# A change to a kernel

A Trainium2 kernel in raw Bass. Each change is traced through the code before it is run; then its result is given, and at the end why.

## The inputs

From the reference program:

~~~python
D_MODEL = 1024
BATCH = 1
SEQ = 512
DEPTH = 2
N_A_LAYERS = DEPTH // 2
N_B_LAYERS = DEPTH - N_A_LAYERS
LRU_WIDTH = D_MODEL * 3 // 2
LRU_BLOCKS = 16
LRU_BLOCK_W = LRU_WIDTH // LRU_BLOCKS
CONV_WIDTH = 4
LRU_C = 8.0
N_Q_HEADS = 16
N_KV_HEADS = 2
GROUP = N_Q_HEADS // N_KV_HEADS
HEAD_DIM = 64
ATT_WIDTH = N_Q_HEADS * HEAD_DIM
WINDOW = 128
BLOCK = 128
EPS = 1e-6
DEPTH_2 = 1
GRID_W = 64
A_HEADS = D_MODEL // (2 * HEAD_DIM)
A_KV_HEADS = A_HEADS // 4
A_WINDOW = 128
A_BLOCK = 128
B_HEADS = D_MODEL // (2 * HEAD_DIM)
B_KH_MAX = 8
B_KW = 16
D_FF = 4 * D_MODEL
A_WIDTH = A_HEADS * HEAD_DIM
A_KV_WIDTH = A_KV_HEADS * HEAD_DIM
B_WIDTH = B_HEADS * HEAD_DIM
IN_WIDTH = A_WIDTH + 2 * A_KV_WIDTH + 3 * B_WIDTH + 2 * D_MODEL
_drawn_inputs = setup_inputs
def setup_inputs(seed=0):
    out = dict(first_inputs(seed))
    for name, value in second_inputs(seed + 1).items():
        if name != "x":
            out[name + "_2"] = value
    return out
def setup_inputs(seed=0):
    import zlib
    import numpy as np
    out = dict(_drawn_inputs(seed))
    spreads = {}
    factors = {'a_norm_g': 5.0,
     'a_gate_r_b': 8.0,
     'a_gate_i_b': 8.0,
     'kv_norm_g': 8.0,
     'k_norm_g': 8.0,
     'b_norm_g': 8.0,
     'q_norm_g': 8.0,
     'sinks': 27.527,
     'norm_mix_2': 8.0,
     'b_gate_2': 200.0,
     'sink_2': 8.0,
     'rpb_2': 43.338,
     'norm_mlp_2': 25.368,
     'norm_final_2': 22.863}
    for name, (base, spread) in spreads.items():
        noise = np.random.default_rng([zlib.crc32(name.encode()), seed]).standard_normal(out[name].shape)
        drawn = base * np.exp(spread * noise) if base else spread * noise
        out[name] = __import__('jax').numpy.asarray(drawn.astype(out[name].dtype))
    for name, factor in factors.items():
        out[name] = (out[name] * factor).astype(out[name].dtype)
    return out
~~~

## The kernel

This version passes the check below. Parts that the changes do not touch are left out, as marked.

~~~python
import concourse.bass as bass
from concourse import mybir
from contextlib import ExitStack
import numpy as np
F = mybir.dt.float32
R = mybir.dt.float32r
ACT = mybir.ActivationFunctionType
ALU = mybir.AluOpType
S = 512
D = 1024
KD = 8
# ... lines 12 to 17 stand in the diff
ROUNDS = 4
BIG = 1.0e30
LOG_AND_EXP = "natural_log_exp_and_others"
EXP_AND_TANH = "exp_and_others"
ORDER = (1, 0, 2)
CHUNKS = [3 * g + m for g in range(4) for m in ORDER]
PAR = {}
PAR_N = 0
for _n, _w in [("a_g", 8), ("kv_g", 8), ("b_g", 8), ("mix_g", 8), ("mlp_g", 8), ("fin_g", 8), ("cw", 48), ("cb", 12),
               ("br", 12), ("bi", 12), ("lam", 12), ("bg", 16), ("gq", 1), ("gk", 1), ("sinks", 16), ("sink2", 8)]:
# ... lines 28 to 37 left out
HBR, HBI, PL4, NL4, HBG, NSK, NSK2, GQ8, TMP = 0, 12, 24, 36, 48, 64, 80, 88, 96
# ... lines 39 to 42 left out
ADDS_TO = {"P1": "11", "P5": "22", "P6": "12", "P3": "12", "P7": "22", "P2": "11", "P4": "21"}
# ... lines 44 to 47 left out
    def wait_ge(self, sem, value):
        if self.had.get(id(sem), 0) < value:
            self.had[id(sem)] = value
            self.e.wait_ge(sem, value)
def merge(lanes):
    heads = []
    for n, lane in enumerate(lanes):
        tick = next(lane, None)
        if tick is not None:
            heads.append((tick, n, lane))
    while heads:
        first = min(heads, key=lambda h: (h[0], h[1]))
        heads.remove(first)
        tick = next(first[2], None)
        if tick is not None:
            heads.append((max(tick, first[0]), first[1], first[2]))
class Chunks:
# ... lines 65 to 71 stand in the diff
        b = self.at % self.ring
        self.at = b + 1
        self.bank[name], self.before[name], self.user[b] = b, self.user.get(b), name
    def take_in(self, name, b):
        self.bank[name], self.before[name], self.user[b] = b, self.user.get(b), name
    def run(self, name, k0, k1, k):
        for i in range(k0, k1):
            self.tiles.append((name, i, i == k - 1))
        if k1 == k:
# ... lines 81 to 90 stand in the diff
            for s in range(2):
                self.bank["dn", r, p, s] = REGION[p][s]
        for n, p in enumerate(PARTS):
            kk = PARTS[:n].count(p)
# ... lines 95 to 97 left out
            self.unit(("form", r, p, kk), 4)
        if r == ROUNDS - 1:
            t = len(self.tiles)
            self.down_unit(r, "P4", 0, [(s, k) for s in range(2) for k in range(KH)])
            for i in range(8):
                self.unit_of.append((len(self.units) + i // 2 % 2, 2 * (i // 4) + i % 2))
            self.units += [(("form", r, "P4", 0), t, t + 5), (("form", r, "P4", 1), t + 2, t + 7)]
    def down_unit(self, r, p, kk, steps):
        for s, k in steps:
# ... lines 107 to 109 left out
            self.tiles.append((name, k, k == KH - 1))
            if k == KH - 1:
                self.end[name] = len(self.tiles) - 1
                self.n_dve += 1
                self.added[name] = self.last_add.get((ADDS_TO[p], s), 0)
# ... lines 115 to 134 stand in the diff
        for name in names:
            self.run(name, 0, ks, k)
        for name in names:
            self.run(name, ks, k, k)
    def one(self, name, k):
        self.take(name)
# ... lines 141 to 145 left out
def gemm_plan():
    ch = Chunks()
    for g in range(4):
# ... lines 149 to 153 left out
        if g == 0:
            for c in range(3):
                ch.take(("conv", c))
            for k in range(KD):
                for c in range(3):
                    ch.run(("conv", c), k, k + 1, KD)
        else:
            for c in range(3 * g, 3 * g + 3):
                ch.one(("conv", c), KD)
        if g == 2:
            ch.take_in(("wa", 1), 6)
        if g > 1:
            ch.run(("wa", 1), 3 * g - 6, 3 * g - 3, 12)
# ... lines 167 to 172 stand in the diff
        ch.run(("wa", j), 0 if j > 1 else 6, 9, 12)
    for j in range(6):
# ... lines 175 to 180 stand in the diff
        ch.one(("bq", c), KD)
    ch.one(("kv", 1), KD)
    ch.ring = 2
    for c in range(4, 16):
        ch.one(("bq", c), KD)
    ch.ring = 3
    ch.group([("wb", j) for j in range(3)], KD, 4)
    ch.ring = 7
    for j in range(3, KD):
        ch.one(("wb", j), KD)
    ch.ring = 3
# ... lines 192 to 207 left out
    ch.ring = 7
# ... lines 209 to 228 left out
def build(nc, xT, wst, par, cst, nbias, wdn, fin, out):
    ctx = ExitStack()
    with ctx:
# ... lines 232 to 237 left out
        ch = gemm_plan()
        n_tiles = len(ch.tiles)
        n_units = len(ch.units)
        ring = [v for v, u in enumerate(ch.units) if u[0][0] == "ring"]
# ... lines 242 to 244 left out
        end = ch.end
# ... lines 246 to 263 left out
        bank = [ctx.enter_context(nc.psum_tensor(f"ps{i}", [128, 512], F))[:, :] for i in range(8)]
        SB, TB, PV, NB = (3, 4), (5, 6), 7, 7
# ... lines 266 to 272 left out
        gu_a, th_a, trr = (sb(n, [128, S], F, ph)[:, :] for n in ("gu", "th", "trr"))
        tii = [sb(f"tii{i}", [128, S], F, ph)[:, :] for i in range(2)]
# ... lines 275 to 339 left out
        warm_done, tile_done, nb_done = (sem(n) for n in ("warm_done", "tile_done", "nb_done"))
# ... lines 341 to 345 left out
        exp_lam, ci_done, xsh_done, th_done, gate_read, a_done, t_done, q2_done, c_done, yh_done = (
# ... lines 347 to 377 left out
        def drvc(a, b):
            return drv[:, a:b]
        ident = C_("ident")
        lo, hi = slice(0, 64), slice(64, 128)
# ... lines 382 to 395 left out
        ev_at, last = {}, 0.0
# ... lines 397 to 407 left out
        def wait_bank(q, name):
            p = ch.before[name]
            if p is None:
                return
            if p[0] == "vt":
                q.wait_ge(v_done, V_NO[p])
            elif p[0] in ("gr", "gi"):
                q.wait_ge(gate_read, ch.frees[p][1])
            else:
                q.wait_ge(ev_done, ev_no(p))
        def unit_free(q, v):
            if v >= NHL:
                q.wait_ge(tile_done, ch.units[v - NHL][2] + 1)
# ... lines 421 to 425 left out
        def form_there(q, r, p, kk):
# ... lines 427 to 430 left out
            else:
                b, done = {"P5": (t14, t1_done), "P6": (b11, t2_done), "P7": (b12, t3_done), "P4": (t14, t4_done)}[p]
                q.wait_ge(done, n)
# ... lines 434 to 454 left out
        for m, job in enumerate(jobs):
            first = {"s": 0, "w": 16, "n": 24}[job["kind"]]
# ... lines 457 to 477 left out
        for kind in SETS:
# ... lines 479 to 485 left out
        def p_tile(m, i):
            ring = Pt1 if jobs[m]["kind"] == "s" else Pt2
            x = 4 * (m - jobs[m]["first"]) + i if jobs[m]["kind"] == "s" else 4 * (m - 16) + i
            return ring[x % len(ring)], len(ring)
        def t_tile(m, kb):
            ring = PT1 if jobs[m]["kind"] == "s" else PT2
# ... lines 492 to 505 left out
        def keys(job):
            return slice(job["k0"] * 128, (job["k0"] + job["nk"]) * 128)
        NORM_AT = [22.0, A_END + 13.2, B_END + 9.8, C_END + 9.8, 4000.0]
        SPLIT = 5
        X_AT = [-8.0, -5.0, 1.0, 1.5, 8.0, 8.5, 9.0, 9.5]
        SQ_AT = [-2.0, -1.0, 6.0, 7.0, 10.0, 11.0, 12.0, 13.0]
        UNIT_AT = {1: 4.0, 2: 8.7, 3: 16.0, 4: 23.0}
# ... lines 513 to 534 stand in the diff
            return ev_at[HEAD_CHUNKS[i]]
        def sum_tick(i):
            return head_tick(i) + (5.2 if i == 0 else 3.6 if i == 4 else 4.6 if i < SPLIT else 5.0)
        def head_bank(i):
# ... lines 539 to 545 stand in the diff
            g, m = c // 3, c % 3
            return ev_at["silu", c + 3] + 0.3 if g < 3 else root_tick(g) + 3.5 + 3.5 * m
        def y_tick(c):
            done = [step_at["prod", m, jobs[m]["nk"] - 1] for m in (7, 15)]
            return max(ev_at["bq", 8 + c] + 2.4, done[c // 4] + 1.4 + (1.1 if c > 3 else 6.0) * (c % 4))
# ... lines 551 to 565 left out
        def _(e):
# ... lines 567 to 579 left out
            def downs():
                for r in range(ROUNDS):
                    for n, (b, quarter, kk) in enumerate([(b11, 11, 0), (b12, 12, 0), (b11, 11, 1), (b12, 12, 1),
# ... lines 583 to 586 left out
                        else:
                            q.wait_ge(tile_done, C_END)
# ... lines 589 to 609 left out
            def biases():
                for h in range(8):
# ... lines 612 to 615 left out
                    q.wait_ge(tile_done, B_END)
                    e.dma_start(bst[h % 4][:, :, :], nbias[h]).then_inc(bias_in[h % 4], 16)
            def swaps():
                yield head_tick(0) + 9.3
                q.wait_ge(qn_done, 1)
                e.dma_start(ke[1][lo, :], qu[0][hi, :]).then_inc(swap_in, 16)
                e.dma_start(ke[0][hi, :], qu[0][lo, :]).then_inc(swap_in, 16)
                yield ev_at["z", 4] + 2.0
                q.wait_ge(ev_done, ev_no(("z", 4)))
                e.dma_start(kea[lo, 1, :], gu_c[0][hi, :]).then_inc(swap_in, 16)
                e.dma_start(kea[hi, 0, :], gu_c[0][lo, :]).then_inc(swap_in, 16)
# ... lines 627 to 637 left out
        def _(e):
            q = Stream(e)
            def x_ready(s, k):
                q.wait_ge(xh_done, 8 * s + k + 1)
                q.wait_ge(xl_done, 8 * s + k + 1)
                return xgh[:, k, :], xgl[:, k, :]
            def conv_there(c):
# ... lines 645 to 667 stand in the diff
                if kind in ("conv", "silu"):
                    return x_ready(0, k)
                if kind in ("gr", "gi"):
                    return conv_there(name[1])
# ... lines 672 to 700 left out
            def down_tile(name, k, high, low, stop):
# ... lines 702 to 708 left out
                e.matmul(o, a, high, start=(k == 0 and not on), stop=False, skip_group_check=on)
                e.matmul(o, a, low, start=False, stop=False, skip_group_check=on)
                e.matmul(o, b, high, start=False, stop=stop, skip_group_check=on).then_inc(tile_done, 1)
            def gemm():
# ... lines 713 to 719 stand in the diff
                        if name[0] == "wb" and ch.bank[name] == 2:
                            q.wait_ge(qn_done, 9)
                        if name[0] == "pb" and ch.bank[name] > 2:
                            q.wait_ge(ol_done, 8)
                    q.wait_ge(hi_done, 1 if t < 3 else u + 2)
                    q.wait_ge(lo_done, 1 if t < 3 else u + 2)
                    if name[0] == "dn":
                        if k == 0 and name[1] == 0:
                            q.wait_ge(xtok_done, 4)
                            q.wait_ge(xd_done, 4)
                        half = slice(512 * (k % 2), 512 * (k % 2) + 512)
                        down_tile(name, k, wh_t[:, u % NHL, half], wl_t[:, u % NHL, half], stop)
# ... lines 732 to 739 stand in the diff
                        q.wait_ge(xh_done, 1)
                        e.matmul(o, high, xgh[:, 0, :], start=True, stop=False)
                        e.matmul(o, low, xgh[:, 0, :], start=False, stop=False)
                        q.wait_ge(xl_done, 1)
                        e.matmul(o, high, xgl[:, 0, :], start=False, stop=False).then_inc(tile_done, 1)
                        continue
                    a, b = moving(name, k)
                    e.matmul(o, high, a, start=(k == 0), stop=False)
                    e.matmul(o, high, b, start=False, stop=False)
                    e.matmul(o, low, a, start=False, stop=stop).then_inc(tile_done, 1)
# ... lines 750 to 768 left out
            def turn_x():
                for s in range(2):
# ... lines 771 to 774 left out
                    for n in (s, 2 + s):
                        for j in range(KD):
                            done = e.transpose(bank[2 * (n // 2) + j // 4][:, blk(j % 4)], xt[:, j, blk(n)], ident)
                        done.then_inc(xturn_done, 1)
            def warm_up():
                yield -60
                q.wait_ge(zero_in, 1)
                for n in (S, S, S // 2):
                    done = e.matmul(bank[6][:, 0:n], ssq[:, 0:128], ssq[:, 0:n], start=True, stop=True)
                done.then_inc(warm_done, 1)
# ... lines 785 to 800 left out
            def turn_v(name, src, tick, o):
# ... lines 802 to 807 left out
                for n in range(NBLK):
                    done = e.transpose(o[:, blk(n)], src[:, blk(n)], ident)
                done.then_inc(vturn_done, 1)
            def scores(kind):
                for m in range(*SETS[kind][:2]):
                    job = jobs[m]
                    for i in (0, 2):
# ... lines 815 to 818 left out
                        for p, r in ((0, lo), (1, hi)):
                            if kind == "s":
# ... lines 821 to 824 left out
                                own, seen = q1[r, 4 * g + a, blk(job["n"])], ke[g][r, keys(job)]
                            elif kind == "w":
# ... lines 827 to 829 left out
                                own, seen = qa[r, a, blk(job["n"])], kea[r, job["g"], keys(job)]
                            else:
# ... lines 832 to 835 left out
                                own = qb[r, c, blk(a)]
# ... lines 837 to 840 left out
                            e.matmul(score_place(m, i + p), own, seen, start=True, stop=True).then_inc(score_done, 1)
            def turns(kind):
                for m in range(*SETS[kind][:2]):
                    job = jobs[m]
                    for kb in range(job["nk"]):
# ... lines 846 to 852 left out
                        for i in range(4):
                            q.wait_ge(nrm_done, 4 * m + i + 1)
                            done = e.transpose(bank[TB[t % 2]][:, blk(i)], p_tile(m, i)[0][:, blk(kb)], ident)
                        done.then_inc(turn_done, 1)
            def prods(kind):
                for m in range(*SETS[kind][:2]):
                    job = jobs[m]
                    half = job["half"]
                    for kb in range(job["nk"]):
# ... lines 862 to 872 left out
                        first, final = kb == 0 and half == 0, kb == job["nk"] - 1 and half == 1
                        if kind == "n":
                            for i in range(2):
                                a = 2 * half + i
                                for p, r in ((0, lo), (1, hi)):
                                    h = 2 * job["c"] + p
                                    done = e.matmul(grid_block(bank[PV][r, :], a), Vb[:, key_block(a, kb), 64 * h:64 * h + 64],
                                                    src[:, blk(2 * i + p)], start=first and i == 0, stop=final and i == 1)
                        else:
                            v = V1 if kind == "s" else Va
                            g = job["g"]
                            for p, r in ((0, lo), (1, hi)):
                                done = e.matmul(bank[PV][r, 256 * half:256 * half + 256], v[:, job["k0"] + kb, 64 * g:64 * g + 64],
                                                src.rearrange("p (c h t) -> p c h t", c=2, h=2)[:, :, p, :], start=first, stop=final)
                        done.then_inc(prod_done, 1)
# ... lines 888 to 896 left out
        def _(e):
# ... lines 898 to 919 left out
            def first_high():
                for k in range(KD):
# ... lines 922 to 924 left out
                    e.activation(xgh[:, k, :], xt[:, k, :], ACT.Copy, scale=P_("a_g", k)).then_inc(xh_done, 1)
# ... lines 926 to 935 left out
            def norm(s):
# ... lines 937 to 939 left out
                if s:
                    q.wait_ge(ev_done, ev_no([("silu", 11), ("bq", 15), ("z", 33)][s - 1]))
                e.activation(rstd, bank[NB], ACT.Ln, bias=C_("eps", 0)).then_inc(ln_done, 1)
                q.wait_ge(ln_done, s + 1)
                e.activation(rstd, rstd, ACT.Exp, scale=-0.5).then_inc(rstd_done, 1)
            def copy_x():
                for s in range(2):
                    for n, h in ((s, 1), (2 + s, 0)):
                        yield UP_AT[0] + (17.5, 27.5)[s] + n // 2
                        q.wait_ge(xturn_done, 2 * s + n // 2 + 1)
                        q.wait_ge(tile_done, C_END)
                        e.activation(xtok[:, n, 512 * h:512 * h + 512], bank[2 * (n // 2) + h], ACT.Copy).then_inc(xtok_done, 1)
            def row_norms():
                for i, n in enumerate((2, 3, 0, 1)):
# ... lines 954 to 959 left out
                    e.activation(stat[:, 1, n:n + 1], stat[:, 0, n:n + 1], ACT.Identity, scale=1.0 / D, bias=C_("eps", 0)).then_inc(half_var, 1)
                for i, n in enumerate((2, 3, 0, 1)):
# ... lines 962 to 968 left out
                    e.activation(stat[:, 3, n:n + 1], stat[:, 2, n:n + 1], ACT.Ln, scale=1.0 / D, bias=stat[:, 1, n:n + 1]).then_inc(row_ln, 1)
                    q.wait_ge(row_ln, i + 1)
                    e.activation(stat[:, 3, 4 + n:5 + n], stat[:, 3, n:n + 1], ACT.Exp, scale=-0.5).then_inc(row_rstd, 1)
                    if n == 1:
                        q.wait_ge(row_rstd, i + 1)
                        q.wait_ge(gain_done, i + 1)
                        e.activation(xtok[:, n, 512:1024], xtok[:, n, 512:1024], ACT.Copy, scale=stat[:, 3, 4 + n:5 + n]).then_inc(out_act, 1)
            def conv(c):
                yield ev_at["conv", c] + 0.8
                q.wait_ge(ev_done, ev_no(("conv", c)))
                q.wait_ge(scan_done, c - 5)
                e.activation(xs[c % 6], ub[c % 2][:, 3:3 + S], ACT.Identity, scale=P_("cw", 36 + c),
                             bias=P_("cb", c)).then_inc(ci_done, 1)
                yield ev_at["conv", c] + 5.0
                q.wait_ge(conv_done[c % 2], 3 * (c // 2) + 3)
                if c >= 4:
                    q.wait_ge(tile_done, end["gi", 3 * ((c - 4) // 3) + 2] + 1)
                e.activation(xsh_t[:, c % 4, :], xs[c % 6], ACT.Copy).then_inc(xsh_done, 1)
            def silu(c):
                yield ev_at["silu", c] + 0.8
                q.wait_ge(ev_done, ev_no(("silu", c)))
                q.wait_ge(silu_done, c)
                e.activation(th_a, gu_a, ACT.Tanh, scale=0.5).then_inc(th_done, 1)
            def gate(c):
                yield gate_tick(c)
                q.wait_ge(drv_done, 24)
# ... lines 995 to 1007 stand in the diff
                q.wait_ge(yl_done, c - 2)
                e.activation(cc[c % 3], trr, ACT.Tanh, scale=drvc(PL4 + c, PL4 + c + 1), bias=drvc(PL4 + c, PL4 + c + 1)).then_inc(t_done, 1)
                yield gate_tick(c) + 3.0
# ... lines 1011 to 1013 left out
            def roots(g):
                yield root_tick(g)
                for c in range(3 * g, 3 * g + 3):
                    q.wait_ge(c2_done, c + 1)
                    e.activation(cc[c % 3], cc[c % 3], ACT.Sqrt, scale=0.25).then_inc(c_done, 1)
# ... lines 1019 to 1022 left out
            def splits(s, j):
# ... lines 1024 to 1027 left out
                if s == 1:
                    q.wait_ge(yl_done, 12)
                    e.activation(y2h[:, j, :], xt[:, j, :], ACT.Copy, scale=P_("kv_g", j)).then_inc(kvh_done, 1)
                q.wait_ge(tile_done, (0, A_X, B_X, C_X)[s])
                e.activation(xgh[:, j, :], xt[:, j, :], ACT.Copy, scale=P_(("", "b_g", "mix_g", "mlp_g")[s], j)).then_inc(xh_done, 1)
# ... lines 1033 to 1059 left out
            def norm_high(s):
                yield NORM_AT[s] - 2.2
                q.wait_ge(sum_done, 4 + 8 * s)
                q.wait_ge(tile_done, (A_END, B_END, C_END)[s - 1])
# ... lines 1064 to 1068 left out
            def head_roots():
                for i in range(9):
                    yield sum_tick(i) + 1.2
                    q.wait_ge(hsum_done, i + 1)
                    e.activation(sq[i % 2], head_bank(i), ACT.Ln, bias=C_("eps", 0)).then_inc(hln_done, 1)
                    q.wait_ge(hln_done, i + 1)
                    e.activation(head_bank(i), sq[i % 2], ACT.Exp, scale=-0.5).then_inc(hrq_done, 1)
                yield sum_tick(8) + 1.3
                e.preload_act_table_set(EXP_AND_TANH)
            def copy_v(n, dst, src, tick):
                yield tick
                q.wait_ge(vturn_done, n)
                q.wait_ge(tile_done, A_END if n == 1 else B_END)
                e.activation(dst, src.rearrange("p (n c) -> p n c", n=NBLK), ACT.Copy).then_inc(v_done, 1)
            def silu_b(c):
# ... lines 1084 to 1086 left out
                e.activation(th_b[c % 2], gu_b[c % 2], ACT.Tanh, scale=0.5).then_inc(th_done, 1)
            def y_high(c):
                yield y_tick(c) + 1.0
                q.wait_ge(y2_done, c + 1)
                q.wait_ge(tile_done, end["kv", 1] + 1)
# ... lines 1092 to 1109 left out
            def turn_copies(kind):
                for m in range(*SETS[kind][:2]):
                    for kb in range(jobs[m]["nk"]):
                        t = jobs[m]["t0"] + kb
                        if t % 2:
                            yield step_at["turn", m, kb] + 0.2
                            o, ring = t_tile(m, kb)
                            q.wait_ge(turn_done, t + 1)
                            q.wait_ge(prod_done, t - ring + 1)
# ... lines 1119 to 1132 left out
            def eighth():
                yield NORM_AT[2] + 8.0
                q.wait_ge(rstd_done, 3)
                q.wait_ge(tile_done, B_END)
                e.activation(rstd8, rstd, ACT.Copy, scale=0.125).then_inc(rstd8_done, 1)
            def gates_c():
                for m in range(16):
# ... lines 1140 to 1145 left out
                    e.activation(th_c[m % 2], gu_c[m % 2], ACT.Tanh, scale=0.5, bias=drvc(HBG + m, HBG + m + 1)).then_inc(gt_done, 1)
            def merged_high():
                for j in range(KD):
# ... lines 1149 to 1151 left out
                    e.activation(mh[:, j, :], mg[:, j, :], ACT.Copy, scale=0.5).then_inc(mh_done, 1)
            def ups(r, c):
                n, pair = 2 * KH * r + c, KH * r + c // 2
# ... lines 1155 to 1157 left out
                if pair > 1:
                    q.wait_ge(fh_done, form_no_((pair - 2) // KH, (pair - 2) % KH, "S"))
                    q.wait_ge(fl_done, form_no_((pair - 2) // KH, (pair - 2) % KH, "S"))
                q.wait_ge(tile_done, C_END)
                e.activation(fa[:, pair % 2, 2 * (c % 2):2 * (c % 2) + 2, :], rl[c % 2].rearrange("p (h t) -> p h t", h=2),
                             ACT.Square).then_inc(fsq_done, 1)
                if c == 2 * KH - 2:
                    yield ev_at[name] + 2.0
                    q.wait_ge(fsq_done, n + 1)
                    e.activation(fh[:, KH - 1, 0, :], fa[:, pair % 2, 1, :], ACT.Copy).then_inc(fh_done, 1)
                if c % 2:
                    yield ev_at[name] + 2.0
                    q.wait_ge(fsq_done, n + 1)
                    if r:
                        q.wait_ge(tile_done, DN_END[r - 1])
                    f0 = 1 if c == 2 * KH - 1 else 0
                    e.activation(fh[:, c // 2, f0:3, :], fa[:, pair % 2, 1 + f0:4, :], ACT.Copy).then_inc(fh_done, 1)
                    yield ev_at[name] + 4.4
                    q.wait_ge(fs_done, 4 * pair + 4)
# ... lines 1177 to 1192 left out
        def _(e):
# ... lines 1194 to 1224 left out
            def derive():
                yield -3.0
                q.wait_ge(par_in, 16)
                for o, src in ((HBR, "br"), (HBI, "bi"), (HBG, "bg")):
                    w = PAR[src][1] - PAR[src][0]
                    e.tensor_scalar(drvc(o, o + w), P_(src), 0.5, None, ALU.mult, ALU.bypass).then_inc(drv_done, 1)
                for o, src in ((NSK, "sinks"), (NSK2, "sink2")):
                    w = PAR[src][1] - PAR[src][0]
                    e.tensor_scalar(drvc(o, o + w), P_(src), -1.0, None, ALU.mult, ALU.bypass).then_inc(drv_done, 1)
# ... lines 1234 to 1239 left out
                e.tensor_scalar(drvc(GQ8, GQ8 + 8), C_("qs1"), P_("gq"), None, ALU.mult, ALU.bypass).then_inc(drv_done, 1)
# ... lines 1241 to 1262 left out
                e.tensor_scalar(drvc(PL4, PL4 + 12), s_, 4.0, None, ALU.mult, ALU.bypass).then_inc(drv_done, 1)
                e.tensor_scalar(drvc(NL4, NL4 + 12), s_, -4.0, None, ALU.mult, ALU.bypass).then_inc(drv_done, 1)
            def scaled(name, o, stage):
                q.wait_ge(tile_done, end[name] + 1)
                q.wait_ge(rstd_done, stage + 1)
                e.tensor_tensor(o, bank[ch.bank[name]], rstd, ALU.mult).then_inc(ev_done, 1)
            def conv(c):
                u, x_ = ub[c % 2], xs[c % 6]
# ... lines 1271 to 1274 left out
                for k in range(3):
# ... lines 1276 to 1278 left out
                    q.wait_ge(ev_done, ev_no(("conv", c)))
                    e.scalar_tensor_tensor(x_, u[:, k:k + S], P_("cw", 12 * k + c), x_, ALU.mult, ALU.add).then_inc(conv_done[c % 2], 1)
# ... lines 1281 to 1283 left out
                if c >= 4:
                    q.wait_ge(tile_done, end["gi", 3 * ((c - 4) // 3) + 2] + 1)
                e.tensor_tensor(xsl_t[:, c % 4, :], x_, f32(xsh_t[:, c % 4, :]), ALU.subtract).then_inc(xsl_done, 1)
            def silu(c):
                yield ev_at["silu", c]
                q.wait_ge(silu_done, c)
                scaled(("silu", c), gu_a, 0)
                yield ev_at["silu", c] + 2.0
                q.wait_ge(th_done, c + 1)
                q.wait_ge(ev_done, ev_no(("silu", c)))
                q.wait_ge(y_done, c - 2)
# ... lines 1295 to 1301 stand in the diff
                q.wait_ge(t_done, c + 1)
                q.wait_ge(q2_done, c + 1)
                e.scalar_tensor_tensor(cc[c % 3], qq[c % 2], 1.0, cc[c % 3], ALU.add, ALU.mult).then_inc(c2_done, 1)
            def scan(c):
# ... lines 1306 to 1313 left out
            def add_x(name):
                j = name[-1]
                q.wait_ge(tile_done, end[name] + 1)
# ... lines 1317 to 1331 left out
            def heads():
                for i in range(9):
                    name = HEAD_CHUNKS[i]
                    yield ev_at[name]
                    q.wait_ge(tile_done, A_END)
                    scaled(name, HEAD_U[i], 1)
            def norm_low(s):
                yield NORM_AT[s] - 1.2
                q.wait_ge(nh_done, s)
                q.wait_ge(tile_done, (A_END, B_END, C_END)[s - 1])
# ... lines 1342 to 1361 left out
            def key_copies():
                yield head_tick(0) + 9.3
                q.wait_ge(qn_done, 1)
                e.tensor_copy(ke[0][lo, :], qu[0][lo, :]).then_inc(ke_done, 1)
                e.tensor_copy(ke[1][hi, :], qu[0][hi, :]).then_inc(ke_done, 1)
# ... lines 1367 to 1377 left out
            def y_mix(c):
# ... lines 1379 to 1385 left out
                q.wait_ge(tile_done, end["kv", 1] + 1)
                e.tensor_tensor(y2l[:, c, :], sgt[:, c, :], f32(y2h[:, c, :]), ALU.subtract).then_inc(y2l_done, 1)
            def biases(kind):
                for m in range(*SETS[kind][:2]):
                    job = jobs[m]
                    w = 128 * job["nk"]
                    for i in range(4):
# ... lines 1393 to 1396 left out
                        pa, ring = p_tile(m, i)
# ... lines 1398 to 1408 left out
                        if kind == "s":
                            h = head(job, i)
                            bias = D1 if job["n"] else D1[:, 128:256]
# ... lines 1412 to 1422 left out
                        if i % 2:
                            pair = 2 * m + i // 2
# ... lines 1425 to 1438 left out
                            q.wait_ge(es1_done, es_no(pair))
                            q.wait_ge(exp_done, x + 1)
                            e.tensor_tensor(es, es, stat_(m, 1, i - 1, i + 1), ALU.add).then_inc(es2_done, 1)
                            q.wait_ge(es2_done, es_no(pair))
# ... lines 1443 to 1446 left out
            def turn_copies(kind):
                for m in range(*SETS[kind][:2]):
                    for kb in range(jobs[m]["nk"]):
                        t = jobs[m]["t0"] + kb
                        if t % 2 == 0:
                            yield step_at["turn", m, kb] + 0.2
                            o, ring = t_tile(m, kb)
                            q.wait_ge(turn_done, t + 1)
                            q.wait_ge(prod_done, t - ring + 1)
# ... lines 1456 to 1551 left out
            def pairs(r, k):
                pair = KH * r + k
# ... lines 1554 to 1589 left out
            def downs(r, p, s):
# ... lines 1591 to 1596 left out
                x_ = acc_(ADDS_TO[p], s)
                e.tensor_tensor(x_, bank[ch.bank[name]], x_, ALU.add).then_inc(ev_done, 1)
            def row_outs():
                for i, n in enumerate((2, 3, 0, 1)):
# ... lines 1601 to 1603 left out
                    x_ = xtok[:, n, 0:512]
                    e.scalar_tensor_tensor(x_, x_, stat[:, 3, 4 + n:5 + n], sq[0], ALU.mult, ALU.mult).then_inc(out_dve, 1)
# ... lines 1606 to 1618 left out
        def _(e):
            q = Stream(e)
            def zeros():
                yield -50
                e.memset(ssq, 0.0).then_inc(zero_in, 1)
                for u in ub:
                    e.memset(u[:, 0:3], 0.0).then_inc(u0_done, 1)
# ... lines 1626 to 1666 left out
            def row_gains():
# ... lines 1668 to 1672 left out
                for i, n in enumerate((2, 3, 0)):
# ... lines 1674 to 1676 left out
                    x_ = xtok[:, n, 512:1024]
                    e.tensor_scalar(x_, x_, stat[:, 3, 4 + n:5 + n], 1.0, ALU.mult, ALU.mult).then_inc(out_pool, 1)
# ... lines 1679 to 1713 left out
def constants():
    c = np.zeros((128, CST_N), np.float32)
    def put(n, v):
        c[:, CST[n][0]:CST[n][1]] = v
# ... lines 1718 to 1729 left out
def tiles(w):
    k, m = w.shape
    return w.reshape(k // 128, 128, m // 128, 128).transpose(2, 0, 1, 3)
def weight_stream(a):
    order = []
    def add(t):
        order.extend(t.reshape(-1, 128, 128))
# ... lines 1737 to 1741 left out
    conv, gate = win[:12][CHUNKS], win[12:][CHUNKS]
    full = np.zeros((2, 4, 384, 384), np.float32)
    for n, name in enumerate(("a_gate_r_w", "a_gate_i_w")):
        for b in range(16):
            j = slice(96 * (b % 4), 96 * (b % 4) + 96)
            full[n, b // 4, j, j] = a[name][0, b]
    wo = tiles(a["a_w_out"][0])[:, CHUNKS]
    for g in range(4):
        if g > 1:
            add(wo[0, 3 * g - 6:3 * g - 3])
        if g == 0:
            add(conv[:3].transpose(1, 0, 2, 3))
        else:
            add(conv[3 * g:3 * g + 3])
# ... lines 1756 to 1775 stand in the diff
    kv, bq = tiles(a["w_kv"]), tiles(a["b_w_in"][0])
    add_seq(np.stack([kv[0], bq[0]]), 2, 7)
    add(bq[1:4])
    add(kv[1])
    add(bq[4:])
    add_seq(tiles(a["b_w_out"][0]), 3, 4)
    z = tiles(a["w_in_2"][0])
# ... lines 1783 to 1802 left out
def down_weights(w):
    w = w.reshape(ROUNDS, 2, 2, 2, 128, 2, 512)
    units = []
# ... lines 1806 to 1809 left out
def params(a):
    p = np.zeros((128, PAR_N), np.float32)
    def put(n, v):
        p[:, PAR[n][0]:PAR[n][1]] = v
    def cols(v):
        return v.reshape(-1, 128).T
    put("a_g", cols(a["a_norm_g"][0]))
    put("kv_g", cols(a["kv_norm_g"]))
    put("b_g", cols(a["b_norm_g"][0]))
    put("mix_g", cols(a["norm_mix_2"][0]))
    put("mlp_g", cols(a["norm_mlp_2"][0]))
    put("fin_g", cols(a["norm_final_2"]))
# ... lines 1822 to 1828 stand in the diff
    put("gk", np.concatenate([a["k_norm_g"]] * 2)[:, None])
    put("sinks", a["sinks"][0][None, :])
    put("sink2", a["sink_2"][0][None, :])
    return p
def neighbour_bias(rpb):
    r, c = np.arange(128) // 16, np.arange(128) % 16
    e_r, e_c = np.arange(128) // 16, np.where(c < 8, c, 48 + c)
    key = np.arange(256)
    kr, kc, kb = key % 128 // 16, key % 16, key // 128
    full = np.full((8, 128, 2, 256), -BIG, np.float32)
    for n, (qr, qc, ck) in enumerate(((r, 8 + c, 16 * kb + kc), (e_r, e_c, 48 * kb + kc))):
        dr, dc = kr[None, :] - qr[:, None] + 7, ck[None, :] - qc[:, None] + 15
        first = np.clip(qc - 8, 0, 48)[:, None]
# ... lines 1842 to 1865 left out
~~~

## The check

Each version is built for the chip and then run in the instruction-level simulator with its race detector on. The run must end, and the outputs must be finite and agree with the reference within bounds. A version can fail by a data race, a semaphore race, a deadlock, NaN or inf, wrong values, a read of memory that it has not written, or a refusal by the build. The simulator fills memory that was never written with NaN and refuses most reads of bytes that still belong to an earlier tile. The race detector takes semaphore waits and drains, with what follows from them, as order. Queue order serves between TensorE's matmuls and transposes, except in the row-tile case below; on another engine it does not order a compute instruction's write after an earlier compute instruction's read, whatever the distance. It also counts as data races, when nothing orders them, two engines on one PSUM bank and 32-partition quadrant, reads included; two matmuls from different row tiles of one tiling mode into one bank and quadrant; and two Pool instructions in which different Q7 cores both read or both write the same 16 partitions, the cores being counted from each operand's start partition. A wait on an engine's compute instruction covers its earlier compute instructions. Most reads of SBUF or PSUM bytes last written under another tensor's name are refused, padding included.

## Change 1, to the kernel above

~~~diff
--- before.py
+++ after.py
@@ -12,6 +12,7 @@
 LW = 1536
 NBLK = 4
 UT = 8
+SHORT = 4
 NRAW = 3
 NHL = 4
 KH = 4
@@ -65,7 +66,7 @@
     def __init__(self):
         self.tiles, self.of, self.bank, self.frees, self.evicted, self.before = [], [], {}, {}, {}, {}
         self.end, self.ring, self.at, self.n_dve, self.n_act, self.user = {}, 7, 0, 0, 0, {}
-        self.at_over = {}
+        self.at_pair = {}
         self.units, self.unit_of = [], []
         self.added, self.last_add = {}, {}
     def take(self, name):
@@ -81,10 +82,12 @@
             self.end[name] = len(self.tiles) - 1
             self.n_dve += 1
             self.frees[name] = ("dve", self.n_dve)
-    def unit(self, kind, size):
-        for first in range(len(self.unit_of), len(self.tiles), size):
-            for s in range(size):
-                self.unit_of.append((len(self.units), s))
+    def unit(self, kind, size, n=None):
+        stop = len(self.unit_of) + n if n else len(self.tiles)
+        while len(self.unit_of) < stop:
+            first = len(self.unit_of)
+            size = min(size, stop - first)
+            self.unit_of += [(len(self.units), s) for s in range(size)]
             self.units.append((kind, first, first + size - 1))
     def downs(self, r):
         for p in REGION:
@@ -115,20 +118,28 @@
                 self.last_add[ADDS_TO[p], s] = self.n_dve
                 self.frees[name] = ("dve", self.n_dve)
     def gates(self, g):
-        c = 3 * g
-        for own, over in (([("gr", c), ("gi", c)], 2), ([("gr", c + 1), ("gr", c + 2)], 0), ([], 3), ([("gi", c + 1), ("gi", c + 2)], 1)):
-            for name in own:
-                self.take(name)
-                self.tiles.append((name, 0, False))
-            if over == 2:
-                self.at_over[g] = len(self.tiles)
-            self.tiles.append((("over", g, over), 1, False))
-            for name in own or [("gr", c), ("gi", c)]:
-                self.end[name] = len(self.tiles) - 1
-        for m in range(c, c + 3):
-            for kind in ("gr", "gi"):
-                self.n_act += 1
-                self.frees[kind, m] = ("act", self.n_act)
+        middle, low, high = 3 * g, 3 * g + 1, 3 * g + 2
+        self.pair(g, 0, opens=(("gr", middle), ("gi", middle)))
+        self.full(low, "gr")
+        self.full(high, "gi")
+        self.pair(g, 1, closes=(middle,))
+        self.pair(g, 2, closes=(low, high))
+        for c in (middle, low, high):
+            self.n_act += 4
+            self.frees["gr", c] = ("act", self.n_act - 1)
+            self.frees["gi", c] = ("act", self.n_act)
+    def full(self, c, alone):
+        for kind in ("gr", "gi"):
+            self.take((kind, c))
+            self.tiles.append(((kind, c), 0, kind == alone))
+    def pair(self, g, n, opens=(), closes=()):
+        for name in opens:
+            self.take(name)
+        if n == 0:
+            self.at_pair[g] = len(self.tiles)
+        self.tiles.append((("pair", g, n), 0 if opens else 1, False))
+        for c in closes:
+            self.end["gr", c] = self.end["gi", c] = len(self.tiles) - 1
     def group(self, names, k, ks):
         for name in names:
             self.take(name)
@@ -167,6 +178,7 @@
         for c in range(3 * g, 3 * g + 3):
             ch.one(("silu", c), KD)
         ch.gates(g)
+    ch.unit(("ring",), UT)
     for j in range(6):
         if j > 1:
             ch.take(("wa", j))
@@ -175,6 +187,7 @@
         ch.run(("wa", j), 9, 12, 12)
     for j in range(6, KD):
         ch.one(("wa", j), 12)
+    ch.unit(("ring",), SHORT, SHORT)
     ch.ring, ch.at = 3, 1
     ch.group([("kv", 0), ("bq", 0)], KD, 7)
     for c in range(1, 4):
@@ -513,22 +526,26 @@
         LOW_AFTER = {u: 1.6 for u in range(1, 5)}
         LOW_AFTER[2] = 0.5
         for g in range(4):
-            places = [end["silu", c] for c in range(3 * g, 3 * g + 3)] + [end["silu", 3 * g + 2] + 8]
+            ends = [end["silu", c] for c in range(3 * g, 3 * g + 3)] + [end["silu", 3 * g + 2] + 8]
+            taps = [ev_at["conv", c] + 2.0 for c in range(3 * g, 3 * g + 3)]
             if g == 0:
-                places = [end["conv", 2]] + places
+                places = [end["conv", 2]] + ends
+            elif g == 1:
+                places = [end["conv", 3]] + taps[1:] + ends
+            elif g == 2:
+                places = [end["conv", 6] - 3] + taps + ends
             else:
-                taps = [ev_at["conv", c] + 2.0 for c in range(3 * g, 3 * g + 3)]
-                places = [end["conv", 3 * g] - (3 if g > 1 else 0)] + taps + places[g < 2:]
+                places = taps + ends
             for tick in places:
                 UNIT_AT[len(UNIT_AT) + 1] = tick
                 LOW_AFTER[len(UNIT_AT)] = 1.75
         for u in range(len(UNIT_AT) + 1, n_units):
             if u < form_no[0, "P1", 0]:
-                UNIT_AT[u] = max(8.0 * u - 20.0, UNIT_AT[u - 1] + 5.0)
+                UNIT_AT[u] = max(ch.units[u][1] - 20.0, UNIT_AT[u - 1] + 5.0)
             else:
                 late = {("P5", 1): 3.2, ("P4", 1): -1.5}.get(ch.units[u][0][2:], 0.0)
                 UNIT_AT[u] = max(ch.units[u - NHL][2] + 2.0 + late, UNIT_AT[u - 1] + 3.2)
-        UNIT_AT[50] += 1.5
+        UNIT_AT[49] += 1.5
         HEAD_CHUNKS = [("kv", 0), ("bq", 0), ("bq", 1), ("bq", 2), ("bq", 3), ("bq", 4), ("bq", 5), ("bq", 6), ("bq", 7)]
         HEAD_U = [qu[0]] + [q1[:, c, :] for c in range(8)]
         def head_tick(i):
@@ -539,7 +556,7 @@
             return bank[2 if i > 4 else TB[1] if i % 2 else PV]
         SUMS = {1: "wa", 2: "wb", 3: "wc"}
         def gate_tick(c):
-            return end["gi", c] + 1.2 + 3.5 * (c % 3 > 1)
+            return end["gi", c - c % 3] + 1.2 + (0.0, 3.0, 6.5)[c % 3]
         def root_tick(g):
             return ev_at["conv", 3 * g + 3] + 1.0 if g < 3 else gate_tick(3 * g + 2) + 5.0
         def scan_tick(c):
@@ -645,23 +662,24 @@
                 q.wait_ge(xsh_done, c + 1)
                 q.wait_ge(xsl_done, c + 1)
                 return xsh_t[:, c % 4, :], xsl_t[:, c % 4, :]
-            def gates_over(g, n, high, low):
-                c = 3 * g
-                if n < 2:
-                    kind = ("gr", "gi")[n]
-                    bits = [(lo, c, (kind, c + 1)), (hi, c, (kind, c + 2))]
+            def gates_pair(g, n, high, low):
+                middle, below, above = 3 * g, 3 * g + 1, 3 * g + 2
+                if n == 0:
+                    bits = [(lo, middle, ("gr", middle)), (hi, middle, ("gi", middle))]
+                    for rows, k, name in bits:
+                        wait_bank(q, name)
+                elif n == 1:
+                    bits = [(slice(96, 128), below, ("gr", middle)), (slice(0, 32), above, ("gi", middle))]
+                    q.wait_ge(tile_done, ch.at_pair[g] + 1)
                 else:
-                    names = [("gr", c), ("gi", c)]
-                    bits = [(slice(96, 128), c + 1, names[n - 2]), (slice(0, 32), c + 2, names[3 - n])]
-                if n == 3:
-                    q.wait_ge(tile_done, ch.at_over[g] + 1)
+                    bits = [(lo, middle, ("gi", below)), (hi, middle, ("gr", above))]
                 bits = [(rows, *conv_there(k), bank[ch.bank[name]]) for rows, k, name in bits]
                 for rows, a, b, o in bits:
-                    e.matmul(o, high[rows], a[rows], start=False, stop=False)
+                    e.matmul(o, high[rows], a[rows], start=(n == 0), stop=False)
                 for rows, a, b, o in bits:
                     e.matmul(o, high[rows], b[rows], start=False, stop=False)
                 for rows, a, b, o in bits:
-                    done = e.matmul(o, low[rows], a[rows], start=False, stop=(n != 2))
+                    done = e.matmul(o, low[rows], a[rows], start=False, stop=(n != 0))
                 done.then_inc(tile_done, 1)
             def moving(name, k):
                 kind = name[0]
@@ -713,7 +731,7 @@
                 for t, (name, k, stop) in enumerate(ch.tiles):
                     yield float(t)
                     u, s = ch.unit_of[t]
-                    if k == 0:
+                    if k == 0 and name[0] != "pair":
                         wait_bank(q, name)
                         if name == ("wa", 0):
                             q.wait_ge(rstd_done, 1)
@@ -732,8 +750,8 @@
                         continue
                     high = wh_t[:, u % NHL, blk(s)]
                     low = wl_t[:, u % NHL, blk(s)]
-                    if name[0] == "over":
-                        gates_over(name[1], name[2], high, low)
+                    if name[0] == "pair":
+                        gates_pair(name[1], name[2], high, low)
                         continue
                     o = bank[ch.bank[name]]
                     if t == 0:
@@ -995,13 +1013,16 @@
                 q.wait_ge(tile_done, end["gr", c] + 1)
                 q.wait_ge(a_done, c)
                 q.wait_ge(t_done, c)
-                e.activation(trr, bank[ch.bank["gr", c]], ACT.Tanh, scale=0.5, bias=drvc(HBR + c, HBR + c + 1)).then_inc(gate_read, 1)
-                q.wait_ge(tile_done, end["gi", c] + 1)
+                x_, y_ = bank[ch.bank["gr", c]], bank[ch.bank["gi", c]]
+                t_ = tii[c % 2]
+                r_, i_ = drvc(HBR + c, HBR + c + 1), drvc(HBI + c, HBI + c + 1)
+                e.activation(trr[lo, :], x_[lo, :], ACT.Tanh, scale=0.5, bias=r_[lo, :]).then_inc(gate_read, 1)
+                e.activation(trr[hi, :], y_[hi, :], ACT.Tanh, scale=0.5, bias=r_[hi, :]).then_inc(gate_read, 1)
                 q.wait_ge(ix_done, c - 1)
-                e.activation(tii[c % 2], bank[ch.bank["gi", c]], ACT.Tanh, scale=0.5,
-                             bias=drvc(HBI + c, HBI + c + 1)).then_inc(gate_read, 1)
+                e.activation(t_[lo, :], x_[hi, :], ACT.Tanh, scale=0.5, bias=i_[hi, :]).then_inc(gate_read, 1)
+                e.activation(t_[hi, :], y_[lo, :], ACT.Tanh, scale=0.5, bias=i_[lo, :]).then_inc(gate_read, 1)
                 yield gate_tick(c) + 1.5
-                q.wait_ge(gate_read, 2 * c + 1)
+                q.wait_ge(gate_read, 4 * c + 2)
                 q.wait_ge(scan_done, c - 2)
                 e.activation(aa[c % 3], trr, ACT.Exp, scale=drvc(NL4 + c, NL4 + c + 1), bias=drvc(NL4 + c, NL4 + c + 1)).then_inc(a_done, 1)
                 q.wait_ge(yh_done, c - 2)
@@ -1295,7 +1316,7 @@
                 e.scalar_tensor_tensor(sg[c % 3], th_a, 1.0, gu_a, ALU.add, ALU.mult).then_inc(silu_done, 1)
             def gate(c):
                 yield gate_tick(c) + 2.0
-                q.wait_ge(gate_read, 2 * c + 2)
+                q.wait_ge(gate_read, 4 * c + 4)
                 q.wait_ge(xsl_done, c + 1)
                 e.scalar_tensor_tensor(xs[c % 6], tii[c % 2], 1.0, xs[c % 6], ALU.add, ALU.mult).then_inc(ix_done, 1)
                 yield gate_tick(c) + 4.0
@@ -1756,20 +1777,23 @@
         if g > 1:
             add(wo[1, 3 * g - 6:3 * g - 3])
         add(gate[3 * g:3 * g + 3])
-        add(full[:, g, 128:256, 128:256])
-        over = np.zeros((2, 128, 128), np.float32)
-        for n in range(2):
-            over[n, 96:128] = full[n, g, 96:128, 128:256]
-            over[n, 0:32] = full[1 - n, g, 256:288, 128:256]
-        add(over[:1])
-        for n in range(2):
-            f = full[n, g]
-            add(f[None, 0:128, 0:128])
-            add(f[None, 256:384, 256:384])
-            add(np.concatenate([f[128:192, 0:128], f[192:256, 256:384]])[None])
-            if n == 0:
-                add(over[1:])
-    add(wo[:2, 6:9])
+        def r_i(rows, first):
+            return np.concatenate([full[n, g, rows, first:first + 64] for n in (0, 1)], axis=1)
+        def i_r(rows, first):
+            return np.concatenate([full[n, g, rows, first:first + 64] for n in (1, 0)], axis=1)
+        pairs = np.zeros((3, 128, 128), np.float32)
+        pairs[0, 0:64], pairs[0, 64:128] = r_i(slice(128, 192), 128), i_r(slice(192, 256), 192)
+        pairs[1, 96:128], pairs[1, 0:32] = r_i(slice(96, 128), 128), i_r(slice(256, 288), 192)
+        pairs[2, 0:64], pairs[2, 64:128] = i_r(slice(128, 192), 64), r_i(slice(192, 256), 256)
+        add(pairs[0:1])
+        add(np.stack([r_i(slice(0, 128), 0), i_r(slice(0, 128), 64)]))
+        add(np.stack([r_i(slice(256, 384), 256), i_r(slice(256, 384), 320)]))
+        add(pairs[1:2])
+        add(pairs[2:3])
+    rest = wo[:2, 6:9].reshape(-1, 128, 128)
+    add(rest[:SHORT])
+    add(np.zeros((UT - SHORT, 128, 128), np.float32))
+    add(rest[SHORT:])
     add(wo[2:6, :9])
     add(wo[:6, 9:])
     add(wo[6:])
@@ -1822,7 +1846,7 @@
     put("cw", np.concatenate([cols(t)[:, CHUNKS] for t in a["a_conv_w"][0]], axis=1))
     put("cb", cols(a["a_conv_b"][0])[:, CHUNKS])
     put("br", cols(a["a_gate_r_b"][0])[:, CHUNKS])
-    put("bi", cols(a["a_gate_i_b"][0])[:, CHUNKS])
+    put("bi", np.roll(cols(a["a_gate_i_b"][0])[:, CHUNKS], 64, axis=0))
     put("lam", cols(a["a_lambda"][0])[:, CHUNKS])
     put("bg", cols(a["b_gate_2"][0]))
     put("gq", np.concatenate([a["q_norm_g"][0]] * 2)[:, None])
~~~

### Trace

1. The hunks in order.
- `SHORT = 4` is new; `at_over` becomes `at_pair`.
- `unit` gains `n` and shortens a final unit.
- `gates` becomes pair 0, two `full` calls, pairs 1 and 2; frees count 4 per chunk.
- The plan gains `ch.unit(("ring",), UT)` after the gate loop and `ch.unit(("ring",), SHORT, SHORT)` after the `wa` tiles.
- `UNIT_AT` ticks and `gate_tick` change.
- `gates_over` becomes `gates_pair`; the wait in `gemm` skips "pair".
- The ACT gate does four half reads; waits on `gate_read` become 4c+2 and 4c+4.
- Weights are re-packed, with zero padding of UT-SHORT tiles; `bi` is rolled by 64.

2. Tile counts per group. Before: four `own` lists of 2, 2, 0 and 2 names plus one over each. With middle 3g, that was 6+4 = 10 tiles if each own name has one. After: pair 0 (1), full low (2), full high (2), pair 1, pair 2: 7 tiles. Weights added: `pairs[0:1]` 1, the stack of 2, the stack of 2, 1, 1: 7. Order agrees: pair 0, low gr/gi, high gr/gi, pair 1, pair 2.

3. Does the ring alignment hold? Tiles through the gates: g=0 gives 24+24+7 = 55; g=1 the same, 110; g=2 has 3 `wa` tiles for each of ("wa",0) and ("wa",1). The printed `ch.run(("wa", 1), 3 * g - 6, 3 * g - 3, 12)` is 3 tiles, and the weights add `wo[0, ...]` and `wo[1, ...]`, so 61 for g=2 and for g=3. Total 55+55+61+61 = 232 = 29·8. So `unit(("ring",), UT)` makes 29 units of 8 exactly, with none shortened. This assumes the hidden lines 149 to 153 and 167 hold nothing else.

4. The short unit. After the gates, `wa` 0 and 1 run 6..9 (6 tiles), then `wo[2:6,:9]` 36, `wo[:6,9:]` 18, and `wo[6:]` 24: 84 tiles. `ch.unit(("ring",), SHORT, SHORT)` has stop = 232+4 = 236, so one unit of 4. The remaining 80 = 10 units of 8 are formed by the later `unit` call, unprinted. In the stream, `rest[:SHORT]`, 4 zero tiles, then `rest[SHORT:]`: rest has 2·3 = 6 tiles, so 2 remain. The stream is thus 8 per unit, with unit 29 holding 4 real tiles. Does the later call start from `len(self.unit_of)`? Yes, `first = len(self.unit_of)`.

5. The total of ring tiles before. Old gates had 10 tiles: 58+58+64+64 = 244, plus 84 = 328 = 41·8. Now 232+84+4 = 320 = 40·8. Thus one unit fewer, which fits `UNIT_AT[50]` becoming `UNIT_AT[49]`. Later sections kept whole units before and keep the same phase now. Do other places use the constant unit size? `UNIT_AT[u] = max(ch.units[u][1] - 20.0, ...)` is adapted from 8u-20. The final-unit wait `ch.units[v - NHL][2] + 1` uses the real last tile. The split ops on a unit work on UT blocks, as the lines left out decide; zeros are finite there. Does the shortening in `unit(..., 4)` for form units bite? `size = min(size, stop - first)` only matters on a remainder, and earlier a remainder would have overfilled.

6. Mathematics of the full tiles. In `r_i(rows, first)` the output columns 0:64 are r of channels first..first+64 and columns 64:128 are i. For low: tile "gr" uses `r_i(0:128, 0)`, so bank gr low = [r 0:64; i 0:64], and tile "gi" = `i_r(0:128, 64)`: [i 64:128; r 64:128]. ACT reads `trr[lo]` from x[lo] (r low), `trr[hi]` from y[hi] (r high), `t_[lo]` from x[hi] (i low) and `t_[hi]` from y[lo] (i high). That agrees. Bias for i: `i_[hi]` for t_[lo] needs the bias of channels 0:64 on partitions 64:128; `np.roll(...,64,axis=0)` puts row p at p+64 mod 128. `i_[lo]` holds 64:128. HBI is derived by `derive` or the lines next to it from `par`, elementwise, so the roll carries.

7. Contributions from the other chunks. Blocks are 96 wide: block 0 is 0:96, block 1 is 96:192, block 2 is 192:288, block 3 is 288:384. Low outputs 0:64 come from inputs 0:96. Outputs 64:128 need inputs 0:96 and 96:192, so input rows 128:192 feed low i_r (bank gi, low): `pairs[2,0:64] = i_r(128:192, 64)`, to ("gi", below). Good. High outputs 256:320 need 192:288 and 288:384, so rows 192:256 feed ("gr", above): `r_i(192:256, 256)`. Good. High 320:384 come only from 288:384. Middle outputs 128:192 need inputs 96:192: rows 128:192 by pair 0, rows 96:128 of low by pair 1. Middle 192:256 need rows 192:288: rows 192:256 by pair 0 and 256:288 by pair 1, as `i_r(256:288,192)` into ("gi", middle) = [i 192:256; r 192:256]. All agree, and `conv_there` gives chunk `below` for rows 96:128 and `above` for 0:32.

8. Chunk identities. `ORDER = (1, 0, 2)`, so CHUNKS 3g is matrix chunk 3g+1 (middle), 3g+1 is low and 3g+2 is high. `full` index 128:256 is the middle. Agrees with step 7.

9. Row-tile hazards. Pair 0: `lo` matmuls into gr middle and `hi` matmuls into gi middle are row tiles (0,64-row and 64,64-row) on different banks; consecutive bits alternate between banks. Per bank only one row tile is used: gr middle takes rows 0:64, gi middle 64:128. Pair 1: gr middle takes rows 96:128, gi middle rows 0:32. Pair 0 used a 64-row tiling and pair 1 a 32-row one, into the same banks from different row tiles. Between them stand two `full` tiles, and `q.wait_ge(tile_done, ch.at_pair[g] + 1)` covers pair 0, which is tile index at_pair[g]; its only increment is `done.then_inc` on its last matmul, which covers earlier ones in program order.

10. Pair 2 writes gi low with rows 0:64 and gr high with rows 64:128, after full 128-row matmuls. Is a full-array matmul followed by a half-row one unordered? The check speaks of row tiles of one tiling mode, and full rows are a different mode. Pair 1 writes other banks than pair 2. Full low follows pair 0 in other banks. So no unordered pair of one mode meets in a bank. The Trainium skill states that MATMULs complete in program order.

11. Accumulation flags. `start=(n == 0)` for pair 0: the first bit loop has start=True on the a matmuls only, one per bank, each covering the whole 128-column output. Full: `start=(k == 0)`, k=0, for each. Stops: pair 0 none, pair 1 closes middle, pair 2 closes gi low and gr high; `kind == alone` stops gr low and gi high. Each last matmul carries the stop for both bits, since the last loop sets it on every bit.

12. Banks. `take` order per group: gr mid, gi mid, gr low, gi low, gr high, gi high; before: gr c, gi c, then gr c+1, gr c+2, gi c+1, gi c+2. Six takes in both. `wait_bank` for a bank last used by ("gr", ...) waits `gate_read >= ch.frees[p][1]`. For gr the frees are 4c+3 and for gi 4c+4. The last read of the gr bank x is the third activation (`t_[lo]` from x[hi]), the fourth reads y. Correct. n_act counts in order c=3g..3g+2, as ACT runs gates by tick.
`wait_bank` in pair 0 is called for both names; in `full` k == 0 gives it. Ring 7 leaves bank 7 (NB), and `take_in(("wa",1),6)` is taken at g=2; the number of takes is unchanged.

13. ACT waits: `q.wait_ge(tile_done, end["gr", c] + 1)`; end gr = end gi = pair 1 for middle, pair 2 for low and high, so both banks are complete. Bank collision: while ACT reads middle after pair 1, PE runs pair 2 in other banks. Good. `trr` write: `t_done >= c` covers the earlier reader Tanh; the Exp reader `a_done >= c`. `tii` by `ix_done >= c-1`. `aa` Exp waits 4c+2: both halves of trr. DVE waits 4c+4: both halves of tii. Cross-partition ACT reads, 64:128 in and 0:64 out, start at legal quadrants; the bias follows the input's partitions `i_[hi]`. The bias starts at the input's partition, as for x_[hi]. The Trainium skill states no rule against that on ScalarE.

14. `gate_tick(c)` uses `end["gi", c - c % 3]` plus 0, 3, 6.5; low waits for pair 2, one tile after. ACT order of gates stays middle, low, high, in line with c. xsh free: `end["gi", 3 * ((c - 4) // 3) + 2]` for c=4 is end gi 2 = pair 2 of g=0, the last reader of chunks 0..2. For c=6: (2//3)=0, slot 2 holds chunk 2: good. For c=7: group 1, slot 3 held chunk 3: good.

15. Deadlock by tick order. PE is queued in tile order; the conv pairs read middle, then low, then high, and pair 0 needs only `conv_there(3g)`. For group g the gates of g-1 must free banks: they need pair 2 of g-1 and ACT. ACT order between units' splits and gates is by UNIT_AT. UNIT_AT has 4 explicit plus 4 + 6 + 7 + 6 entries: g=0 1+4=5, g=1 1+2+4=7, g=2 1+3+4=8, g=3 3+4=7, total 4+27 = 31. Units 1..31; 29 gate units plus two of `wa`, unit 29 short. Is each early enough? Group 1 starts at unit 55/8 = 6.9; units 5..9 are placed in group 0, ending tick about 56 against unit 9 needed at tile 72. Group 1's seven give units 10..16, needed at tiles 80..128; the last three come at ends 94, 102 and 110, at units 14, 15 and 16. Group 2's eight give 17..24, needed at 136..192, the first placed at about 134-3 or less. Forming unit v needs unit v-4 done: unit 17 needs unit 13 done, tile 112, below. Unit 24 at end silu+8, about 171, needs unit 20 (tiles 160..167): met. Group 3 gives 25..31: unit 25 needs tile 175, placed at conv 9 tap, beyond that; unit 31 needs unit 27 (216..223), placed at about 225+8 = 233. No placement runs before its free, nor after need (unit 31 starts at tile 244).

16. Fifth and later: unit 32 at max(units[32][1]-20, UNIT_AT[31]+5): units[32] starts 236+16 = 252, giving 232 against about 238. Needed at 252. Frees: unit 28 ends at 231. Fine.

17. Weighed: no fault found on printed lines. The riskiest new access is pair 1 accumulating from other row tiles into pair 0's banks, closed by `q.wait_ge(tile_done, ch.at_pair[g] + 1)`. The residue is in the tick ordering against hidden lanes. The forecast is that the version will pass.

Verdict before the run: it passes the check (chance of passing: 77 in 100).

### Result

The version passed the check.

## Why change 1 passed

A near version deadlocked:

~~~text
DeadlockException: Deadlock detected!
simulate(): machine quiescent with 12 timeline(s) still parked — deadlock:
  Core 0: ACT waits for an instruction of its own.
  Core 0: ACT is stuck at I-6632 (EventSemaphore, just before kernel.py:1019): a_done (Sem152) is 0 and must be >= 1. ACT I-6638 (Activation, kernel.py:1027) would add 1, but comes 5 instructions after this wait, on the same engine; 11 more instructions would add to it.
[cut]
~~~

From that version to this one:

~~~diff
--- before.py
+++ after.py
@@ -557,5 +557,5 @@
         SUMS = {1: "wa", 2: "wb", 3: "wc"}
         def gate_tick(c):
-            return end["gi", c] + 1.2 + 3.5 * (c % 3 > 1)
+            return end["gi", c - c % 3] + 1.2 + (0.0, 3.0, 6.5)[c % 3]
         def root_tick(g):
             return ev_at["conv", 3 * g + 3] + 1.0 if g < 3 else gate_tick(3 * g + 2) + 5.0
~~~

ACT takes instructions from its lanes by tick, through `merge`. A chunk's `gate` lane has three parts: the half reads at `gate_tick(c)`, the Exp that raises `a_done` and the Tanh that raises `t_done` at +1.5, and a third at +3.0. The next chunk's first part waits `a_done` and `t_done` at `c`, so it must be queued after the earlier +1.5 part.

In the new `gates`, pair 1 closes the middle chunk at tile X and pair 2 closes low and high at X+1. The near version's `end["gi", c] + 1.2` puts middle at X+1.2, its Exp at X+2.7, and low's first part at X+2.2. ACT then meets low's `a_done >= 1` before the Exp that supplies it. The message says this: `a_done` is 0, and I-6638 on the same engine comes 5 instructions after the wait.

The passing line counts from `end["gi", c - c % 3]` with offsets 0, 3 and 6.5: middle X+1.2, Exp X+2.7, low X+4.2 with its Exp at X+5.7, high X+7.7. In the earlier passing kernel low ended three tiles after middle, which gave the same X+4.2.

The deciding rule comes from the code and the message: a wait must not be queued on an engine ahead of the instruction on that engine that must raise its semaphore to the awaited value.

On a chip. No chip run of this version is shown, and a pass in the simulator leaves that open.

The trace in hindsight. The forecast was right, but the deciding risk was only half traced. Step 14 gives the new offsets and says the ACT order stays middle, low, high; it never compares low's first part with middle's Exp at +1.5, the order the near version broke.

False: step 3, "hidden lines 149 to 153 and 167": the diff prints line 167. Step 9, "two `full` tiles": two calls, four tiles. Step 15, "4 explicit plus 4 + 6 + 7 + 6 entries": 5, 7, 8 and 7, as its own next count has it; "29 gate units plus two of `wa`": entries 1 to 31 cover gate units 1 to 28 and units 29, 30 and 31; "134-3": conv 6 ends at tile 120, so 117.

Steps 3 to 5 rested partly on left-out lines; the pass settles the unit alignment in the simulator.

To carry over. When a change moves the tile indices that queue ticks are computed from, recompute the ticks of every part of neighbouring lanes on one engine, and check that each wait still falls after the part that raises its semaphore.
